# A change to a kernel

A Trainium2 kernel in raw Bass for eight cores. Each change is traced through the code before it is run; then its result is given, and at the end why.

## The inputs

From the reference program:

~~~python
D_MODEL = 1024
BATCH = 8
SEQ = 2048
DEPTH = 2
HEAD_DIM = 64
HEADS_PER_GROUP = 4
DILATION_PATTERNS = ((128, 1), (512, 4), (2048, 16))
N_DIL_GROUPS = len(DILATION_PATTERNS)
N_ATTN_HEADS = N_DIL_GROUPS * HEADS_PER_GROUP
ATTN_WIDTH = N_ATTN_HEADS * HEAD_DIM
ATTN_OUT_WIDTH = HEADS_PER_GROUP * HEAD_DIM
POOL_WINDOWS = (2, 4, 8, 16)
POOL_GROUP_WIDTH = 128
POOL_WIDTH = len(POOL_WINDOWS) * POOL_GROUP_WIDTH
N_BRANCHES = 2
IN_WIDTH = 3 * ATTN_WIDTH + POOL_WIDTH + N_BRANCHES * D_MODEL
N_BUCKETS = 32
MAX_DISTANCE = 1024
N_EXPERT_GROUPS = 8
EXPERTS_PER_GROUP = 8
N_EXPERTS = N_EXPERT_GROUPS * EXPERTS_PER_GROUP
TOP_K_IN_GROUP = 2
D_EXPERT = 512
MOE_BLOCK = 128
EPS = 1e-6
NEG_INF = -1e30
def setup_inputs(seed: int = 0) -> dict:
    key = jax.random.key(seed)
    ks = jax.random.split(key, 16)
    f32 = jnp.float32
    nrm = lambda k, shape, fan_in: jax.random.normal(k, shape, f32) * (fan_in ** -0.5)
    return {
        "x": jax.random.normal(ks[0], (BATCH, SEQ, D_MODEL), f32),
        "rel_bias": jax.random.normal(ks[1], (N_BUCKETS, N_ATTN_HEADS), f32) * 0.3,
        "norm_mix_g": 1.0 + 0.02 * jax.random.normal(ks[2], (DEPTH, D_MODEL), f32),
        "w_in": nrm(ks[3], (DEPTH, D_MODEL, IN_WIDTH), D_MODEL),
        "pool_w": nrm(ks[4], (DEPTH, len(POOL_WINDOWS), POOL_GROUP_WIDTH, POOL_GROUP_WIDTH), POOL_GROUP_WIDTH),
        "pool_scale": 1.0 + 0.1 * jax.random.normal(ks[5], (DEPTH, POOL_WIDTH), f32),
        "w_proj_attn": nrm(ks[6], (DEPTH, ATTN_OUT_WIDTH, D_MODEL), ATTN_OUT_WIDTH),
        "w_proj_pool": nrm(ks[7], (DEPTH, POOL_WIDTH, D_MODEL), POOL_WIDTH),
        "w_out": nrm(ks[8], (DEPTH, D_MODEL, D_MODEL), D_MODEL),
        "norm_ffn_g": 1.0 + 0.02 * jax.random.normal(ks[9], (DEPTH, D_MODEL), f32),
        "w_router_group": nrm(ks[10], (DEPTH, D_MODEL, N_EXPERT_GROUPS), D_MODEL),
        "w_router_expert": nrm(ks[11], (DEPTH, N_EXPERT_GROUPS, D_MODEL, EXPERTS_PER_GROUP), D_MODEL),
        "w_gate_e": nrm(ks[12], (DEPTH, N_EXPERTS, D_MODEL, D_EXPERT), D_MODEL),
        "w_up_e": nrm(ks[13], (DEPTH, N_EXPERTS, D_MODEL, D_EXPERT), D_MODEL),
        "w_down_e": nrm(ks[14], (DEPTH, N_EXPERTS, D_EXPERT, D_MODEL), D_EXPERT),
        "norm_final_g": 1.0 + 0.02 * jax.random.normal(ks[15], (D_MODEL,), f32),
    }
~~~

## The kernel

This version passes the check below. Parts that the changes do not touch are left out, as marked.

~~~python
import math
import numpy as np
import concourse.bass as bass
import concourse.mybir as mybir
from concourse.bass_utils import run_bass_kernel_spmd
F32 = mybir.dt.float32
BF16 = mybir.dt.bfloat16
I32 = mybir.dt.int32
ALU = mybir.AluOpType
AF = mybir.ActivationFunctionType
AX = mybir.AxisListType
S_ = 2048
D = 1024
NT = 16
# ... lines 15 to 26 stand in the diff
def tok_slice(dil, sub, blk):
    st = sub + dil * 128 * blk
# ... lines 29 to 41 left out
        for step in range(1, NATT + 1):
# ... lines 43 to 48 left out
def build():
# ... lines 50 to 56 left out
    w_out_d = dt("w_out", [2, D, D])
    wr_d = dt("wr", [2, D, 72])
    wg_d = dt("w_gate_e", [2, 64, D, 512])
    wu_d = dt("w_up_e", [2, 64, D, 512])
    wd_d = dt("w_down_e", [2, 64, 512, D])
    gvec_d = dt("gvec", [128, 5, D])
# ... lines 63 to 70 stand in the diff
        if name not in sems:
            sems[name] = nc.alloc_semaphore(name)
        return sems[name]
    base = (nc.sbuf_base + 63) // 64 * 64
    def at(name, shape, d, off):
        return nc.alloc_sbuf_tensor_at(name, shape, d, offset=base + off)
    h = at("h", [128, NT, D], F32, 0)
# ... lines 78 to 90 stand in the diff
    A0 = P0 + 49152
    wh = [at("wh%d" % i, [128, 8, 3, 128], BF16, A0 + 6144 * i) for i in range(2)]
    qA0 = [at("qA0_%d" % i, [128, S_], BF16, A0 + 12288 + 4096 * i) for i in range(2)]
    q0B = [at("q0B_%d" % i, [128, S_], BF16, A0 + 20480 + 4096 * i) for i in range(2)]
    kAB = [at("kAB%d" % i, [128, S_], BF16, A0 + 28672 + 4096 * i) for i in range(2)]
# ... lines 96 to 106 left out
    wpa = at("wpa", [128, 4, D], BF16, Q0)
    wpp = at("wpp", [128, 4, D], BF16, Q0 + 8192)
    wo = at("wo", [128, 8, D], BF16, Q0 + 16384)
    wgt = [at("wgt%d" % i, [128, 8, 2, 128], BF16, Q0 + 32768 + 4096 * i) for i in range(2)]
    g0 = at("g0", [128, 512], F32, Q0 + 40960)
    g1 = at("g1", [128, 512], F32, Q0 + 43008)
# ... lines 113 to 146 stand in the diff
    Tb = [Bx[i][:].bitcast(BF16).rearrange("p (c n) -> p c n", c=8) for i in range(2)]
    sc_banks = [B[2], B[3], Bx[0]]
    pv_banks = [B[4], B[5], Bx[1]]
    ident = cf[:, C_ID:C_ID + 128]
    tri = cf[:, C_TRI:C_TRI + 128]
    ones = cf[:, C_ONE:C_ONE + 128]
    sel65 = cf[:, C_SEL:C_SEL + 64]
    iota64 = cf[:, C_IOTA:C_IOTA + 64]
    xtk = lambda tt: xnT[:, tt // 2, (tt % 2) * 1024:(tt % 2) * 1024 + 1024]
    sA = lambda j: smA[:, j, :]
    bc = lambda ap2, n: ap2.unsqueeze(2).to_broadcast([128, NT, n])
    order = list(attn_order())
# ... lines 159 to 166 stand in the diff
    def phase_end(eng, me):
        phase_no[me] += 1
# ... lines 169 to 173 left out
        for tt in range(NT):
# ... lines 175 to 180 left out
    def pe_attn(e, l):
        n_pp = 0
        e.wait_ge(sem("attn_clear"), 7 * (l + 1))
        for kind, a, b in order:
# ... lines 185 to 211 left out
            else:
                hd, u = a, b
                _, sub, blk, kts = units[u]
# ... lines 215 to 253 left out
        for k, what in enumerate(POOL_ORDER):
# ... lines 255 to 268 left out
    def pe_gate(e, l):
        for nm in ("wpa", "wpp", "wo"):
            e.wait_ge(sem(nm), 16 * (l + 1))
        for tb in range(4):
            tsl = slice(tb * 512, (tb + 1) * 512)
            for dc in range(8):
                it = tb * 8 + dc
                G = l * 32 + it
# ... lines 277 to 295 left out
                if dc > 0:
                    e.wait_ge(sem("gate_s1"), G)
# ... lines 298 to 301 left out
            for i in range(8):
                ti, nh = i // 2, i % 2
# ... lines 304 to 317 left out
    def pe_router(e, l):
        e.wait_ge(sem("wr"), 16 * (l + 1))
        for tt in range(NT):
            e.wait_ge(sem("xf"), l * NT + tt + 1)
            for half in range(2):
                if tt >= 2:
                    e.wait_ge(sem("xfT_act" if half == 0 else "xfT_dve"), l * NT + tt - 1)
                bk = 2 + 2 * (tt % 2) + half
                for c4 in range(4):
                    c = half * 4 + c4
                    t = e.transpose(out=B[bk][:, c4 * 128:(c4 + 1) * 128], in_=xf2[tt % 2][:, c * 128:(c + 1) * 128],
                                    identity=ident)
                t.then_inc(sem("xf_tp"), 1)
            if tt > 0:
# ... lines 332 to 337 stand in the diff
                o = B[half][:, t8 * 64:(t8 + 1) * 64]
# ... lines 339 to 395 stand in the diff
        for l in range(2):
            pe_norm(e, l)
# ... lines 398 to 410 left out
    def act_stats(e, n):
        for tt in range(NT):
            if n == 0:
                e.wait_ge(sem("h_in%d" % tt), 16)
            if tt >= 2:
                e.wait_ge(sem("ssq"), n * NT + tt - 1)
            e.activation(out=junk[tt % 2][:], in_=h[:, tt, :], func=AF.Square,
                         accum_out=ssq[:, tt:tt + 1]).then_inc(sem("ssq"), 1)
        e.wait_ge(sem("var"), n + 1)
        e.activation(out=rstd[:], in_=rstd[:], func=AF.Sqrt).then_inc(sem("root"), 1)
    def act_norm(e, l):
        for tt in range(0, NT, 2):
            e.wait_ge(sem("xn_tp"), l * NT + tt + 1)
            e.copy(out=xnT[:, :, tt * 128:(tt + 1) * 128], in_=Tb[0]).then_inc(sem("xnT_act"), 1)
    def act_attn(e, l):
        e.wait_ge(sem("attn_clear"), 7 * (l + 1))
        n_pp = 0
        for kind, a, b in order:
            if kind == "proj":
# ... lines 430 to 432 left out
                if i < 4:
# ... lines 434 to 436 left out
                    e.activation(out=q0B[p % 2][64:128, tsl], in_=pp[64:128, :], func=AF.Copy,
                                 scale=0.125).then_inc(sem("q_out"), 1)
# ... lines 439 to 447 left out
    def act_denom(e, l):
        for i in range(16):
# ... lines 450 to 454 left out
            e.activation(out=rec[0:64, :], in_=rec[0:64, :], func=AF.Exp, scale=-1.0).then_inc(sem("rec"), 1)
    def act_pool(e, l):
        e.wait_ge(sem("u_clear"), 2 * (l + 1))
        e.wait_ge(sem("pscale"), 16)
        for k, what in enumerate(POOL_ORDER):
# ... lines 460 to 462 left out
            for tb in range(4):
# ... lines 464 to 466 left out
                else:
                    t = e.activation(out=mixedT[:, g, tb * 512:(tb + 1) * 512], in_=B[tb][:], func=AF.Copy,
                                     scale=pscale[:, l * 4 + g:l * 4 + g + 1])
                t.then_inc(sem("pool_out"), 1)
    def act_gate(e, l):
        for it in range(32):
            G = l * 32 + it
            e.wait_ge(sem("gate_g0"), G + 1)
            if it > 0:
                e.wait_ge(sem("gate_t1"), G)
            e.activation(out=g0[:], in_=B[2][:], func=AF.Sigmoid).then_inc(sem("gate_s0"), 1)
            e.wait_ge(sem("gate_g1"), G + 1)
            if it > 0:
                e.wait_ge(sem("gate_t2"), G)
            e.activation(out=g1[:], in_=B[3][:], func=AF.Sigmoid).then_inc(sem("gate_s1"), 1)
    def act_router(e, l):
        for tt in range(NT):
# ... lines 484 to 486 left out
            e.copy(out=xfT2[tt % 2][:, 0:4, :],
                   in_=B[2 + 2 * (tt % 2)][:].rearrange("p (a b) -> p a b", a=4)).then_inc(sem("xfT_act"), 1)
        e.wait_ge(sem("t8"), l + 1)
# ... lines 490 to 519 stand in the diff
            act_norm(e, l)
            phase_end(e, "act")
# ... lines 522 to 530 left out
            act_router(e, l)
            phase_end(e, "act")
# ... lines 533 to 538 stand in the diff
        return t.then_inc(sem("dve"), 1)
    def after_step(e):
        e.wait_ge(sem("dve"), steps[0])
    def dve_rstd(e, n):
        e.wait_ge(sem("ssq"), (n + 1) * NT)
        e.tensor_scalar(out=rstd[:], in0=ssq[:], scalar1=1.0 / D, scalar2=1e-6, op0=ALU.mult,
                        op1=ALU.add).then_inc(sem("var"), 1)
        e.wait_ge(sem("root"), n + 1)
        step(e.reciprocal(out=rstd[:], in_=rstd[:]))
        after_step(e)
        e.wait_ge(sem("gv"), 16 * (n + 1))
# ... lines 550 to 552 left out
    def dve_norm(e, l):
        for tt in range(NT):
# ... lines 555 to 557 left out
            if tt % 2 == 1:
                e.wait_ge(sem("xn_tp"), l * NT + tt + 1)
                e.tensor_copy(out=xnT[:, :, tt * 128:(tt + 1) * 128], in_=Tb[1]).then_inc(sem("xnT_dve"), 1)
    def dve_attn(e, l):
        e.wait_ge(sem("attn_clear"), 7 * (l + 1))
        n_pp = 0
        for kind, a, b in order:
# ... lines 565 to 577 left out
            else:
                hd, u = a, b
                _, sub, blk, kts = units[u]
# ... lines 581 to 614 left out
    def dve_gate(e, l):
        for tb in range(4):
            for dc in range(8):
                it = tb * 8 + dc
                G = l * 32 + it
                e.wait_ge(sem("gate_pa"), G + 1)
                e.wait_ge(sem("gate_s0"), G + 1)
                e.tensor_tensor(out=t1[:], in0=g0[:], in1=B[0][:], op=ALU.mult).then_inc(sem("gate_t1"), 1)
                e.wait_ge(sem("gate_pb"), G + 1)
                e.wait_ge(sem("gate_s1"), G + 1)
                e.tensor_tensor(out=t2[:], in0=g1[:], in1=B[1][:], op=ALU.mult).then_inc(sem("gate_t2"), 1)
                e.wait_ge(sem("gate_t2"), G + 1)
                if dc == 0 and tb > 0:
                    e.wait_ge(sem("wo_mm"), l * 32 + tb * 8)
                e.tensor_tensor(out=yT[:, dc, :], in0=t1[:], in1=t2[:], op=ALU.add).then_inc(sem("gate_y"), 1)
                e.wait_ge(sem("gate_y"), G + 1)
            for i in range(8):
                tt, nsl = tb * 4 + i // 2, slice(i % 2 * 512, (i % 2 + 1) * 512)
                e.wait_ge(sem("wo_mm"), l * 32 + tb * 8 + i + 1)
                e.tensor_tensor(out=h[:, tt, nsl], in0=h[:, tt, nsl], in1=B[i % 4][:], op=ALU.add).then_inc(sem("resid"), 1)
    def dve_logits(e, l, tt):
        e.wait_ge(sem("logit"), l * NT + tt + 1)
        e.tensor_copy(out=lgA[:, tt, :], in_=B[tt % 2][:, 0:72]).then_inc(sem("logit_out"), 1)
    def dve_router(e, l):
        T = NT
        for tt in range(NT):
            if tt >= 2:
                e.wait_ge(sem("xf_tp"), 2 * (l * NT + tt - 1))
                e.wait_ge(sem("xtok"), l * NT + tt - 1)
            dve_norm_tile(e, tt, xf2[tt % 2][:]).then_inc(sem("xf"), 1)
# ... lines 645 to 647 left out
            e.tensor_copy(out=xfT2[tt % 2][:, 4:8, :],
                          in_=B[3 + 2 * (tt % 2)][:].rearrange("p (a b) -> p a b", a=4)).then_inc(sem("xfT_dve"), 1)
            if tt > 0:
# ... lines 651 to 656 stand in the diff
        e.tensor_tensor(out=t8A[:], in0=lgA[:, :, 0:8], in1=bc(sA(0), 8), op=ALU.subtract).then_inc(sem("t8"), 1)
        e.wait_ge(sem("t8_exp"), l + 1)
        step(e.tensor_reduce(out=sA(2), in_=t8A[:], axis=AX.X, op=ALU.add))
        after_step(e)
        step(e.reciprocal(out=sA(3), in_=sA(2)))
        step(e.tensor_scalar(out=t8A[:], in0=ohgA[:], scalar1=-1.0, scalar2=1e9, op0=ALU.add, op1=ALU.mult))
        after_step(e)
        step(e.tensor_tensor(out=emA[:].rearrange("p t (g e) -> p t g e", g=8),
                             in0=lgA[:, :, 8:72].rearrange("p t (g e) -> p t g e", g=8),
                             in1=t8A[:].unsqueeze(3).to_broadcast([128, T, 8, 8]), op=ALU.add))
        after_step(e)
        step(e.tensor_reduce(out=sA(4), in_=emA[:], axis=AX.X, op=ALU.max))
        after_step(e)
        step(e.tensor_tensor(out=oh1A[:], in0=emA[:], in1=bc(sA(4), 64), op=ALU.is_equal))
        after_step(e)
        step(e.scalar_tensor_tensor(out=em2A[:], in0=oh1A[:], scalar=-1e9, in1=emA[:], op0=ALU.mult, op1=ALU.add))
        after_step(e)
        step(e.tensor_reduce(out=sA(5), in_=em2A[:], axis=AX.X, op=ALU.max))
        after_step(e)
        step(e.tensor_tensor(out=oh2A[:], in0=em2A[:], in1=bc(sA(5), 64), op=ALU.is_equal))
        e.tensor_tensor(out=sA(6), in0=sA(5), in1=sA(4), op=ALU.subtract).then_inc(sem("gap"), 1)
        e.wait_ge(sem("gap_exp"), l + 1)
        step(e.tensor_scalar(out=sA(8), in0=sA(7), scalar1=1.0, scalar2=None, op0=ALU.add))
        after_step(e)
        step(e.reciprocal(out=sA(9), in_=sA(8)))
        after_step(e)
        step(e.tensor_tensor(out=sA(10), in0=sA(9), in1=sA(3), op=ALU.mult))
# ... lines 684 to 744 stand in the diff
        for l in range(2):
# ... lines 746 to 762 left out
        for tt in range(NT):
# ... lines 764 to 783 left out
    def pool_gate(e, l):
# ... lines 785 to 788 left out
        for it in range(32):
            dc = it % 8
            if it >= 2:
                e.wait_ge(sem("gate_g1"), l * 32 + it - 1)
# ... lines 793 to 849 stand in the diff
            pool_pool(e, l)
# ... lines 851 to 857 left out
    def sp_gv(e, n):
        e.dma_start(out=gv[:], in_=gvec_d[:, n, :]).then_inc(sem("gv"), 16)
    def sp_program(e):
        e.dma_start(out=cf[:], in_=cf_d).then_inc(sem("cf"), 16)
        e.dma_start(out=pscale[:], in_=pscale_d).then_inc(sem("pscale"), 16)
        for tt in range(NT):
            e.dma_start(out=h[:, tt, :], in_=x_d[tt * 128:(tt + 1) * 128, :]).then_inc(sem("h_in%d" % tt), 16)
        for l in range(2):
# ... lines 866 to 896 stand in the diff
            e.wait_ge(sem("ob"), tt + 1)
# ... lines 898 to 916 left out
def _host_consts(rel_bias):
    kk = np.arange(128)[:, None]
# ... lines 919 to 928 left out
    cf = np.zeros((128, C_N), np.float32)
# ... lines 930 to 933 left out
    for g, w in enumerate(POOLW):
        e = np.ones(16, np.float32)
        for i in range(8):
            cnt = min(i + w - w // 2, S_) - max(i - w // 2, 0)
            e[i] = w / cnt
            ii = S_ - 8 + i
            cnt = min(ii + w - w // 2, S_) - max(ii - w // 2, 0)
# ... lines 941 to 946 stand in the diff
           w_router_group, w_router_expert, w_gate_e, w_up_e, w_down_e, norm_final_g, _cores=8):
    f = lambda a: np.ascontiguousarray(np.asarray(a, dtype=np.float32))
    x = f(x)
    rel_bias = f(rel_bias)
    biasT, cf = _host_consts(rel_bias)
    gvec = np.stack([f(norm_mix_g)[0], f(norm_ffn_g)[0], f(norm_mix_g)[1], f(norm_ffn_g)[1], f(norm_final_g)], 0)
    gvec = np.ascontiguousarray(np.broadcast_to(gvec[None], (128, 5, D)))
    pscale = np.ascontiguousarray(f(pool_scale).reshape(2, 4, 128).transpose(2, 0, 1).reshape(128, 8))
    wre = f(w_router_expert).transpose(0, 2, 1, 3).reshape(2, D, 64)
    wr = np.ascontiguousarray(np.concatenate([f(w_router_group), wre], axis=2))
# ... lines 957 to 971 left out
~~~

## The check

Each version is built for the chip and then run in the instruction-level simulator with its race detector on. The run must end, and the outputs must be finite and agree with the reference within bounds. A version can fail by a data race, a semaphore race, a deadlock, NaN or inf, wrong values, a read of memory that it has not written, or a refusal by the build. The simulator fills memory that was never written with NaN and refuses most reads of bytes that still belong to an earlier tile.

## Change 1, to the kernel above

~~~diff
--- before.py
+++ after.py
@@ -15,12 +15,15 @@
 INW = 4864
 CAPG = 384
 CAPE = 128
+NOV = 31
+NCOL = 96
 NEGM = -30000.0
 GROUPS = ((1, 0), (4, 1), (16, 2))
 POOLW = (2, 4, 8, 16)
 C_ID, C_TRI, C_ONE, C_IOTA, C_EDGE, C_SEL = 0, 128, 256, 384, 768, 832
-C_N = 896
-NSLOT, NPRE = 8, 4
+C_ID2, C_P2, C_I2K = 896, 928, 929
+C_N = 993
+NSLOT, NPRE = 9, 4
 NPROJ, NATT = 24, 32
 def bias_index(h, ty):
     return h * 3 + ty if h < 8 else 24 + (h - 8)
@@ -63,8 +66,8 @@
     pscale_d = dt("pscale", [128, 8])
     bias_d = dt("biasT", [128, 28, 128])
     cf_d = dt("cf32", [128, C_N])
-    xg_d = dt("xg_scr", [64 * CAPE, D], BF16, kind="Internal")
-    yg_d = dt("yg_scr", [64 * CAPE, D], BF16, kind="Internal")
+    xt_d = dt("xt_scr", [S_, D], BF16, kind="Internal")
+    y2_d = dt("y2_scr", [2 * S_, D], BF16, kind="Internal")
     out_d = dt("out", [S_, D], kind="ExternalOutput")
     sems = {}
     def sem(name):
@@ -78,13 +81,13 @@
     xnT = at("xnT", [128, 8, S_], BF16, 65536)
     biasT = at("biasT_s", [128, 28, 128], BF16, 98304)
     cf = at("cf", [128, C_N], F32, 105472)
-    gv = at("gv", [128, D], F32, 109056)
-    pscale = at("pscale_s", [128, 8], F32, 113152)
-    identb = at("identb", [128, 128], BF16, 113216)
-    ssq = at("ssq", [128, NT], F32, 113472)
-    rstd = at("rstd", [128, NT], F32, 113536)
-    P0 = 115712
-    junk = [at("junk0", [128, D], BF16, 113600), at("junk1", [128, D], BF16, P0 + 95040)]
+    gv = at("gv", [128, D], F32, 109504)
+    pscale = at("pscale_s", [128, 8], F32, 113600)
+    identb = at("identb", [128, 128], BF16, 113664)
+    ssq = at("ssq", [128, NT], F32, 113920)
+    rstd = at("rstd", [128, NT], F32, 113984)
+    P0 = 116096
+    junk = [at("junk0", [128, D], BF16, 114048), at("junk1", [128, D], BF16, P0 + 94656)]
     xnb = [at("xnb%d" % i, [128, D], BF16, P0 + 2048 * i) for i in range(2)]
     oT = at("oT", [128, 4, S_], BF16, P0)
     accO = at("accO", [128, 4, S_], F32, P0 + 16384)
@@ -113,34 +116,58 @@
     t1 = at("t1", [128, 512], F32, Q0 + 45056)
     t2 = at("t2", [128, 512], F32, Q0 + 47104)
     yT = at("yT", [128, 8, 512], BF16, Q0 + 49152)
-    desti = at("desti", [128, NT, 2], I32, P0)
-    cwt = at("cwt", [128, NT, 2], F32, P0 + 128)
-    wslot = [at("ws%d" % i, [128, 4096], BF16, P0 + 256 + 8192 * i) for i in range(NSLOT)]
-    R0 = P0 + 256 + 8192 * NPRE
-    destf = at("destf", [128, NT, 2], F32, R0)
-    wr = at("wr_s", [128, 8, 72], F32, R0 + 128)
-    xf2 = [at("xf%d" % i, [128, D], F32, R0 + 2432 + 4096 * i) for i in range(2)]
-    xfT2 = [at("xfT%d" % i, [128, 8, 128], F32, R0 + 10624 + 4096 * i) for i in range(2)]
-    lgA = at("lgA", [128, NT, 72], F32, R0 + 18816)
-    ohgA = at("ohgA", [128, NT, 8], F32, R0 + 23424)
-    t8A = at("t8A", [128, NT, 8], F32, R0 + 23936)
-    R1 = R0 + 24448
-    emA = at("emA", [128, NT, 64], F32, R1)
-    em2A = at("em2A", [128, NT, 64], F32, R1 + 4096)
-    oh1A = at("oh1A", [128, NT, 64], F32, R1 + 8192)
-    oh2A = at("oh2A", [128, NT, 64], F32, R1 + 12288)
-    ohEA = at("ohEA", [128, NT, 64], F32, R1 + 16384)
-    t64A = at("t64A", [128, NT, 64], F32, R1 + 20480)
-    csA = at("csA", [128, NT, 64], F32, R1 + 24576)
-    rankA = at("rankA", [128, NT, 64], F32, R1 + 28672)
-    smA = at("smA", [128, 16, NT], F32, R1 + 32768)
-    E0 = P0 + 256 + 8192 * NSLOT
-    xe = [at("xe%d" % i, [128, D], BF16, E0 + 2048 * i) for i in range(2)]
-    xeT = [at("xeT%d" % i, [128, 8, 128], BF16, E0 + 4096 + 2048 * i) for i in range(2)]
-    sil = [at("sil%d" % i, [128, 512], F32, E0 + 8192 + 2048 * i) for i in range(2)]
-    hw = [at("hw%d" % i, [128, 512], BF16, E0 + 12288 + 1024 * i) for i in range(2)]
-    ye = [at("ye%d" % i, [128, D], BF16, E0 + 14336 + 2048 * i) for i in range(2)]
-    gy = [at("gy%d" % i, [128, D], BF16, E0 + 18432 + 2048 * i) for i in range(3)]
+    xix = at("xix", [128, NCOL], I32, P0)
+    yix = at("yix", [128, NCOL], I32, P0 + 384)
+    cws = at("cws", [128, NCOL], F32, P0 + 768)
+    wix = at("wix", [128, 32], I32, P0 + 1152)
+    wslot = [at("ws%d" % i, [128, 4096], BF16, P0 + 1536 + 8192 * (i + i // 4) if i < 8 else 65536) for i in range(NSLOT)]
+    wov = [at("wov%d" % i, [128, 4096], BF16, 73728 + 8192 * i) for i in range(3)]
+    XE0 = P0 + 1536 + 8192 * NPRE
+    R0 = XE0 + 8192
+    wr = at("wr_s", [128, 8, 72], F32, R0)
+    XF0 = R0 + 2304
+    xf2 = [at("xf%d" % i, [128, D], F32, XF0 + 4096 * i) for i in range(2)]
+    xfT2 = [at("xfT%d" % i, [128, 8, 128], F32, XF0 + 8192 + 4096 * i) for i in range(2)]
+    emA = at("emA", [128, NT, 64], F32, XF0)
+    em2A = at("em2A", [128, NT, 64], F32, XF0 + 4096)
+    t64A = at("t64A", [128, NT, 64], F32, XF0 + 8192)
+    csA = at("csA", [128, NT, 64], F32, XF0 + 12288)
+    ohr = [at("ohr%d" % k, [128, NT, 128], F32, XF0 + 8192 * k) for k in range(2)]
+    lgA = at("lgA", [128, NT, 72], F32, XF0 + 16384)
+    ohgA = at("ohgA", [128, NT, 8], F32, XF0 + 20992)
+    t8A = at("t8A", [128, NT, 8], F32, XF0 + 21504)
+    R1 = XF0 + 22016
+    oh1A = at("oh1A", [128, NT, 64], F32, R1)
+    oh2A = at("oh2A", [128, NT, 64], F32, R1 + 4096)
+    ohEA = at("ohEA", [128, NT, 64], F32, R1 + 8192)
+    val = [at("val%d" % k, [128, NT, 2, NCOL], F32, R1 + 12288 * k) for k in range(2)]
+    ovc = at("ovc", [128, 32, 64], F32, R1 + 12288)
+    R2 = R1 + 24576
+    smA = at("smA", [128, 12, NT], F32, R2)
+    code = at("code", [128, 2, NT], F32, R2 + 768)
+    codei = at("codei", [128, 2 * NT], I32, R2 + 896)
+    ri = at("ri", [128, 2 * NT], I32, R2 + 1024)
+    qi = at("qi", [128, 2 * NT], I32, R2 + 1152)
+    ei = at("ei", [128, 2 * NT], I32, R2 + 1280)
+    oi = at("oi", [128, 2 * NT], I32, R2 + 1408)
+    rf = at("rf", [128, 2 * NT], F32, R2 + 1536)
+    colf = at("colf", [128, 2 * NT], F32, R2 + 1664)
+    tmp32 = [at("tmp32_%d" % i, [128, 32], F32, R2 + 1792 + 128 * i) for i in range(3)]
+    cnti = at("cnti", [128, 64], I32, R2 + 2176)
+    nov = at("nov", [128, 64], F32, R2 + 2432)
+    ovend = at("ovend", [128, 64], F32, R2 + 2688)
+    tab = at("tab", [128, 64], F32, R2 + 2944)
+    zero64 = at("zero64", [128, 64], F32, R2 + 3200)
+    t96 = at("t96", [128, NCOL], F32, R2 + 3456)
+    y96 = at("y96", [128, NCOL], F32, R2 + 3840)
+    assert R2 + 4224 <= 212800
+    xe = [at("xe%d" % i, [128, D], BF16, XE0 + 2048 * i) for i in range(4)]
+    E0 = P0 + 1536 + 8192 * 9
+    xeT = [at("xeT%d" % i, [128, 8, 128], BF16, E0 + 2048 * i) for i in range(2)]
+    sil = [at("sil%d" % i, [128, 512], F32, E0 + 4096 + 2048 * i) for i in range(2)]
+    hw = [at("hw%d" % i, [128, 512], BF16, E0 + 8192 + 1024 * i) for i in range(2)]
+    ye = [at("ye%d" % i, [128, D], BF16, E0 + 10240 + 2048 * i) for i in range(3)]
+    yt = [at("yt%d" % i, [128, 2, D], BF16, 73728 + 4096 * i) for i in range(4)]
     ob = [at("ob%d" % i, [128, D], F32, P0 + 4096 * i) for i in range(2)]
     B = [nc.alloc_psum_tensor("ps_B%d" % i, [128, 512], F32) for i in range(6)]
     Bx = [nc.alloc_psum_tensor("ps_Bx%d" % i, [128, 512], F32) for i in range(2)]
@@ -159,8 +186,20 @@
     units = [(hd,) + u for hd in range(12) for u in attn_units(hd)]
     def wview(m):
         return wslot[m % NSLOT][:].rearrange("p (c n) -> p c n", c=4 if m % 3 == 2 else 8)
+    blocks = []
+    for ex_ in range(64):
+        blocks.append(("main", ex_, ex_))
+        if ex_ % 2 == 1 and ex_ // 2 < NOV:
+            blocks.append(("over", ex_ // 2, 64 + ex_ // 2))
+    NBLK = len(blocks)
+    place = {b[2]: i for i, b in enumerate(blocks)}
+    def block_weight(i, j):
+        kind, n, _ = blocks[i]
+        if kind == "main":
+            return wview(3 * n + j)
+        return wov[j][:].rearrange("p (c n) -> p c n", c=4 if j == 2 else 8)
     def w_loaded(l, m):
-        per = [len(range(s, 192, NSLOT)) for s in range(NSLOT)]
+        per = [len(range(s_, 192, NSLOT)) for s_ in range(NSLOT)]
         return 16 * (l * per[m % NSLOT] + m // NSLOT + 1)
     ENGINES = ("pe", "act", "dve", "pool", "sp")
     phase_no = {e: 0 for e in ENGINES}
@@ -332,6 +371,8 @@
                 pe_logits(e, l, tt - 1)
         pe_logits(e, l, NT - 1)
         e.wait_ge(sem("onehots"), l + 1)
+        e.matmul(out=B[2][:, 0:64], lhsT=ones, rhs=csA[:, NT - 1, :], start=True, stop=False)
+        e.matmul(out=B[2][:, 0:64], lhsT=ones, rhs=ohEA[:, NT - 1, :], start=False, stop=True).then_inc(sem("count_mm"), 1)
         for half in range(2):
             for t8 in range(8):
                 tt = half * 8 + t8
@@ -339,57 +380,69 @@
                 e.matmul(out=o, lhsT=tri, rhs=ohEA[:, tt, :], start=True, stop=False)
                 t = e.matmul(out=o, lhsT=ones, rhs=csA[:, tt, :], start=False, stop=True)
             t.then_inc(sem("rank_mm"), 1)
+        for i in range(32):
+            e.wait_ge(sem("val"), l * 32 + i + 1)
+            t = e.matmul(out=B[3][:, 0:2 * NCOL], lhsT=ohr[i // NT][:, i % NT, :],
+                         rhs=val[i // NT][:, i % NT, :, :].rearrange("p a b -> p (a b)"), start=(i == 0), stop=(i == 31))
+        t.then_inc(sem("slots_mm"), 1)
     def bank(i):
         return B[i % 6]
-    def pe_expert_b(e, l, ex):
-        X = l * 64 + ex
-        n = dn_bank(ex)
+    def up_bank(i):
+        return 0 if i == 0 else 4 * i - 2
+    def dn_bank(i):
+        return 4 * i + 4 if i < NBLK - 1 else 4 * i + 2
+    bank_use = {}
+    for i_ in range(NBLK):
+        bank_use[up_bank(i_)] = ("sil", i_)
+        bank_use[up_bank(i_) + 1] = ("hw", i_)
+        bank_use[dn_bank(i_)] = ("ye0", i_)
+        bank_use[dn_bank(i_) + 1] = ("ye1", i_)
+    def wait_bank(e, l, n):
+        if n >= 6:
+            what, i = bank_use[n - 6]
+            e.wait_ge(sem(what), l * NBLK + i + 1)
+    def wait_weight(e, l, i, j):
+        kind, n, _ = blocks[i]
+        if kind == "main":
+            e.wait_ge(sem("ws%d" % ((3 * n + j) % NSLOT)), w_loaded(l, 3 * n + j))
+        else:
+            e.wait_ge(sem("wov%d" % j), 16 * (l * NOV + n + 1))
+    def pe_down(e, l, i):
+        X = l * NBLK + i
+        n = dn_bank(i)
+        w = block_weight(i, 2)
         e.wait_ge(sem("hw"), X + 1)
-        e.wait_ge(sem("ws%d" % ((3 * ex + 2) % NSLOT)), w_loaded(l, 3 * ex + 2))
+        wait_weight(e, l, i, 2)
         for nh in range(2):
             wait_bank(e, l, n + nh)
             for fc in range(4):
-                t = e.matmul(out=bank(n + nh)[:], lhsT=hw[ex % 2][:, fc * 128:(fc + 1) * 128],
-                             rhs=wview(3 * ex + 2)[:, fc, nh * 512:(nh + 1) * 512], start=(fc == 0), stop=(fc == 3))
+                t = e.matmul(out=bank(n + nh)[:], lhsT=hw[i % 2][:, fc * 128:(fc + 1) * 128],
+                             rhs=w[:, fc, nh * 512:(nh + 1) * 512], start=(fc == 0), stop=(fc == 3))
             t.then_inc(sem("down%d" % nh), 1)
-    def up_bank(ex):
-        return 0 if ex == 0 else 4 * ex - 2
-    def dn_bank(ex):
-        return 4 * ex + 4 if ex < 63 else 4 * 63 + 2
-    bank_use = {}
-    for ex_ in range(64):
-        bank_use[up_bank(ex_)] = ("sil", ex_)
-        bank_use[up_bank(ex_) + 1] = ("hw", ex_)
-        bank_use[dn_bank(ex_)] = ("ye0", ex_)
-        bank_use[dn_bank(ex_) + 1] = ("ye1", ex_)
-    def wait_bank(e, l, n):
-        if n >= 6:
-            what, ex = bank_use[n - 6]
-            e.wait_ge(sem(what), l * 64 + ex + 1)
     def pe_experts(e, l):
-        for ex in range(64):
-            k = ex % 2
-            X = l * 64 + ex
-            e.wait_ge(sem("xe%d" % k), 16 * (l * 32 + ex // 2 + 1))
-            if ex >= 2:
+        for i in range(NBLK):
+            k = i % 2
+            X = l * NBLK + i
+            e.wait_ge(sem("xe%d" % (i % 4)), 16 * (l * len(range(i % 4, NBLK, 4)) + i // 4 + 1))
+            if i >= 2:
                 e.wait_ge(sem("xeT"), X - 1)
             for c in range(8):
-                t = e.transpose(out=Tb[k][:, c, :], in_=xe[k][:, c * 128:(c + 1) * 128], identity=identb[:])
+                t = e.transpose(out=Tb[k][:, c, :], in_=xe[i % 4][:].rearrange("p (q c) -> p c q", c=8)[:, c, :], identity=identb[:])
             t.then_inc(sem("xe_tp"), 1)
             e.wait_ge(sem("xeT"), X + 1)
             for j in range(2):
-                m = 3 * ex + j
-                n = up_bank(ex) + j
+                n = up_bank(i) + j
+                w = block_weight(i, j).rearrange("p c (q f) -> p c f q", f=4)
                 wait_bank(e, l, n)
-                e.wait_ge(sem("ws%d" % (m % NSLOT)), w_loaded(l, m))
+                wait_weight(e, l, i, j)
                 for fc in range(4):
                     for c in range(8):
-                        t = e.matmul(out=bank(n)[:, fc * 128:(fc + 1) * 128], lhsT=wview(m)[:, c, fc * 128:(fc + 1) * 128],
+                        t = e.matmul(out=bank(n)[:, fc * 128:(fc + 1) * 128], lhsT=w[:, c, fc, :],
                                      rhs=xeT[k][:, c, :], start=(c == 0), stop=(c == 7))
                 t.then_inc(sem("gate_mm" if j == 0 else "up_mm"), 1)
-            if ex > 0:
-                pe_expert_b(e, l, ex - 1)
-        pe_expert_b(e, l, 63)
+            if i > 0:
+                pe_down(e, l, i - 1)
+        pe_down(e, l, NBLK - 1)
     def pe_program(e):
         e.wait_ge(sem("identb"), 1)
         e.wait_ge(sem("biasT"), 16)
@@ -490,30 +543,26 @@
         e.activation(out=t8A[:], in_=t8A[:], func=AF.Exp).then_inc(sem("t8_exp"), 1)
         e.wait_ge(sem("gap"), l + 1)
         e.activation(out=sA(7), in_=sA(6), func=AF.Exp).then_inc(sem("gap_exp"), 1)
-        for half in range(2):
-            e.wait_ge(sem("rank_mm"), l * 2 + half + 1)
-            e.copy(out=rankA[:, half * 8:(half + 1) * 8, :],
-                   in_=B[half][:].rearrange("p (a c) -> p a c", c=64)).then_inc(sem("rank"), 1)
     def act_experts(e, l):
-        for ex in range(65):
-            if ex < 64:
-                X = l * 64 + ex
-                k = ex % 2
+        for i in range(NBLK + 1):
+            if i < NBLK:
+                X = l * NBLK + i
+                k = i % 2
                 e.wait_ge(sem("xe_tp"), X + 1)
-                if ex >= 2:
+                if i >= 2:
                     e.wait_ge(sem("up_mm"), X - 1)
                 e.copy(out=xeT[k][:], in_=Tb[k]).then_inc(sem("xeT"), 1)
                 e.wait_ge(sem("gate_mm"), X + 1)
-                if ex >= 2:
+                if i >= 2:
                     e.wait_ge(sem("hw"), X - 1)
-                e.activation(out=sil[k][:], in_=bank(up_bank(ex))[:], func=AF.Silu).then_inc(sem("sil"), 1)
-            if ex > 0:
-                X = l * 64 + ex - 1
-                k = (ex - 1) % 2
+                e.activation(out=sil[k][:], in_=bank(up_bank(i))[:], func=AF.Silu).then_inc(sem("sil"), 1)
+            if i > 0:
+                X = l * NBLK + i - 1
+                c = blocks[i - 1][2]
                 e.wait_ge(sem("down0"), X + 1)
-                if ex >= 3:
-                    e.wait_ge(sem("yg%d" % k), 16 * (l * 32 + (ex - 1) // 2))
-                e.copy(out=ye[k][:, 0:512], in_=bank(dn_bank(ex - 1))[:]).then_inc(sem("ye0"), 1)
+                wait_ye(e, l, i - 1)
+                e.activation(out=ye[(i - 1) % 3][:, 0:512], in_=bank(dn_bank(i - 1))[:], func=AF.Copy,
+                             scale=cws[:, c:c + 1]).then_inc(sem("ye0"), 1)
     def act_program(e):
         for l in range(2):
             act_stats(e, 2 * l)
@@ -533,6 +582,9 @@
             act_experts(e, l)
             phase_end(e, "act")
         act_stats(e, 4)
+    def wait_ye(e, l, i):
+        if i >= 3:
+            e.wait_ge(sem("ys%d" % (i % 3)), 16 * (l * len(range(i % 3, NBLK, 3)) + i // 3))
     steps = [0]
     def step(t):
         steps[0] += 1
@@ -651,6 +703,7 @@
                 dve_logits(e, l, tt - 1)
         dve_logits(e, l, NT - 1)
         e.wait_ge(sem("logit_out"), (l + 1) * NT)
+        e.wait_ge(sem("xtok"), (l + 1) * NT)
         step(e.tensor_reduce(out=sA(0), in_=lgA[:, :, 0:8], axis=AX.X, op=ALU.max))
         after_step(e)
         step(e.tensor_tensor(out=ohgA[:], in0=lgA[:, :, 0:8], in1=bc(sA(0), 8), op=ALU.is_equal))
@@ -684,61 +737,104 @@
         after_step(e)
         step(e.tensor_tensor(out=sA(11), in0=sA(10), in1=sA(7), op=ALU.mult))
         step(e.tensor_tensor(out=ohEA[:], in0=oh1A[:], in1=oh2A[:], op=ALU.add))
-        e.wait_ge(sem("cs_clear"), l + 1)
+        step(e.memset(csA[:, 0, :], 0.0))
         for tt in range(1, NT):
             after_step(e)
             step(e.tensor_tensor(out=csA[:, tt, :], in0=csA[:, tt - 1, :], in1=ohEA[:, tt - 1, :], op=ALU.add))
         after_step(e)
-        e.tensor_copy(out=t64A[:, 0, 0:1], in_=csA[:, 15, 0:1]).then_inc(sem("onehots"), 1)
+        e.memset(zero64[:], 0.0).then_inc(sem("onehots"), 1)
         e.wait_ge(sem("onehots"), l + 1)
-        e.wait_ge(sem("rank"), 2 * (l + 1))
+        e.wait_ge(sem("count_mm"), l + 1)
+        step(e.tensor_scalar(out=cnti[:], in0=B[2][:, 0:64], scalar1=127.0, scalar2=None, op0=ALU.add))
+        after_step(e)
+        step(e.tensor_scalar(out=cnti[:], in0=cnti[:], scalar1=7, scalar2=None, op0=ALU.logical_shift_right))
+        after_step(e)
+        step(e.tensor_scalar(out=nov[:], in0=cnti[:], scalar1=-1.0, scalar2=0.0, op0=ALU.add, op1=ALU.max))
+        after_step(e)
+        step(e.tensor_tensor_scan(out=ovend[:], data0=nov[:], data1=zero64[:], initial=0.0, op0=ALU.add, op1=ALU.add))
+        after_step(e)
+        step(e.tensor_tensor(out=tab[:], in0=ovend[:], in1=nov[:], op=ALU.subtract))
+        after_step(e)
+        step(e.scalar_tensor_tensor(out=tab[:], in0=tab[:], scalar=131072.0, in1=cf[:, C_I2K:C_I2K + 64], op0=ALU.mult, op1=ALU.add))
+        after_step(e)
+        for half in range(2):
+            e.wait_ge(sem("rank_mm"), l * 2 + half + 1)
+            step(e.tensor_tensor(out=emA[:, half * 8:(half + 1) * 8, :], in0=B[half][:].rearrange("p (a c) -> p a c", c=64),
+                                 in1=tab[:].unsqueeze(1).to_broadcast([128, 8, 64]), op=ALU.add))
+        after_step(e)
         for k, ohk in ((0, oh1A), (1, oh2A)):
-            step(e.tensor_tensor(out=t64A[:], in0=ohk[:], in1=rankA[:], op=ALU.mult))
+            step(e.tensor_tensor(out=t64A[:], in0=ohk[:], in1=emA[:], op=ALU.mult))
             after_step(e)
-            step(e.tensor_reduce(out=sA(12 + k), in_=t64A[:], axis=AX.X, op=ALU.add))
+            step(e.tensor_reduce(out=code[:, k, :], in_=t64A[:], axis=AX.X, op=ALU.add))
             after_step(e)
-            step(e.tensor_tensor(out=t64A[:], in0=ohk[:], in1=iota64.unsqueeze(1).to_broadcast([128, T, 64]), op=ALU.mult))
-            after_step(e)
-            step(e.tensor_reduce(out=sA(14 + k), in_=t64A[:], axis=AX.X, op=ALU.add))
-            after_step(e)
-            step(e.scalar_tensor_tensor(out=destf[:, :, k], in0=sA(14 + k), scalar=float(CAPE), in1=sA(12 + k),
-                                        op0=ALU.mult, op1=ALU.add))
-            step(e.tensor_scalar(out=sA(1), in0=sA(12 + k), scalar1=float(CAPE), scalar2=1e6, op0=ALU.is_ge, op1=ALU.mult))
-            after_step(e)
-            step(e.tensor_tensor(out=destf[:, :, k], in0=destf[:, :, k], in1=sA(1), op=ALU.add))
-            after_step(e)
-            step(e.tensor_scalar(out=sA(1), in0=sA(12 + k), scalar1=float(CAPE), scalar2=None, op0=ALU.is_lt))
-            after_step(e)
-            step(e.tensor_tensor(out=cwt[:, :, k], in0=sA(10 + k), in1=sA(1), op=ALU.mult))
-            after_step(e)
-        e.tensor_copy(out=desti[:], in_=destf[:]).then_inc(sem("desti"), 1)
-    def dve_expert_b(e, l, ex):
-        X = l * 64 + ex
-        k = ex % 2
+        step(e.tensor_copy(out=codei[:], in_=code[:].rearrange("p a b -> p (a b)")))
+        after_step(e)
+        step(e.tensor_scalar(out=ri[:], in0=codei[:], scalar1=127, scalar2=None, op0=ALU.bitwise_and))
+        step(e.tensor_scalar(out=qi[:], in0=codei[:], scalar1=7, scalar2=15, op0=ALU.logical_shift_right, op1=ALU.bitwise_and))
+        step(e.tensor_scalar(out=ei[:], in0=codei[:], scalar1=11, scalar2=63, op0=ALU.logical_shift_right, op1=ALU.bitwise_and))
+        step(e.tensor_scalar(out=oi[:], in0=codei[:], scalar1=17, scalar2=None, op0=ALU.logical_shift_right))
+        after_step(e)
+        step(e.tensor_copy(out=rf[:], in_=ri[:]))
+        step(e.tensor_tensor(out=tmp32[0][:], in0=oi[:], in1=qi[:], op=ALU.add))
+        after_step(e)
+        step(e.scalar_tensor_tensor(out=tmp32[1][:], in0=tmp32[0][:], scalar=63.0, in1=ei[:], op0=ALU.add, op1=ALU.subtract))
+        after_step(e)
+        step(e.scalar_tensor_tensor(out=tmp32[2][:], in0=qi[:], scalar=0.0, in1=tmp32[1][:], op0=ALU.is_gt, op1=ALU.mult))
+        after_step(e)
+        step(e.tensor_tensor(out=colf[:], in0=tmp32[2][:], in1=ei[:], op=ALU.add))
+        after_step(e)
+        for i in range(32):
+            k, tt = i // NT, i % NT
+            iot = cf[:, C_IOTA:C_IOTA + 128]
+            e.tensor_scalar(out=ohr[k][:, tt, :], in0=iot, scalar1=rf[:, i:i + 1], scalar2=None, op0=ALU.is_equal)
+            e.tensor_scalar(out=val[k][:, tt, 0, :], in0=iot[:, 0:NCOL], scalar1=colf[:, i:i + 1],
+                            scalar2=cf[:, C_ID2 + i:C_ID2 + i + 1], op0=ALU.is_equal, op1=ALU.mult)
+            e.tensor_scalar(out=val[k][:, tt, 1, :], in0=iot[:, 0:NCOL], scalar1=colf[:, i:i + 1],
+                            scalar2=sA(10 + k)[:, tt:tt + 1], op0=ALU.is_equal, op1=ALU.mult).then_inc(sem("val"), 1)
+        e.wait_ge(sem("slots_mm"), l + 1)
+        step(e.tensor_scalar(out=t96[:], in0=B[3][:, 0:NCOL], scalar1=0.0, scalar2=1.0e6, op0=ALU.is_equal, op1=ALU.mult))
+        step(e.tensor_copy(out=cws[:], in_=B[3][:, NCOL:2 * NCOL]))
+        after_step(e)
+        step(e.scalar_tensor_tensor(out=yix[:], in0=B[3][:, 0:NCOL], scalar=-1.0, in1=t96[:], op0=ALU.add, op1=ALU.add))
+        after_step(e)
+        e.tensor_scalar(out=xix[:], in0=yix[:], scalar1=1, scalar2=None, op0=ALU.logical_shift_right).then_inc(sem("slots"), 1)
+        e.wait_ge(sem("slots"), l + 1)
+        step(e.tensor_tensor(out=ovc[:], in0=ovend[:].unsqueeze(1).to_broadcast([128, 32, 64]),
+                             in1=cf[:, C_IOTA:C_IOTA + 32].unsqueeze(2).to_broadcast([128, 32, 64]), op=ALU.is_le))
+        after_step(e)
+        step(e.tensor_reduce(out=tmp32[0][:], in_=ovc[:], axis=AX.X, op=ALU.add))
+        after_step(e)
+        step(e.tensor_scalar(out=tmp32[1][:], in0=tmp32[0][:], scalar1=63.5, scalar2=1.0e6, op0=ALU.is_gt, op1=ALU.mult))
+        after_step(e)
+        step(e.scalar_tensor_tensor(out=tmp32[2][:], in0=tmp32[0][:], scalar=128.0, in1=tmp32[1][:], op0=ALU.mult, op1=ALU.add))
+        after_step(e)
+        e.tensor_scalar(out=wix[:], in0=tmp32[2][:], scalar1=cf[:, C_P2:C_P2 + 1], scalar2=float(l * 8192),
+                        op0=ALU.add, op1=ALU.add).then_inc(sem("wix"), 1)
+    def dve_down(e, l, i):
+        X = l * NBLK + i
+        c = blocks[i][2]
         e.wait_ge(sem("down1"), X + 1)
-        if ex >= 2:
-            e.wait_ge(sem("yg%d" % k), 16 * (l * 32 + ex // 2))
-        e.tensor_copy(out=ye[k][:, 512:1024], in_=bank(dn_bank(ex) + 1)[:]).then_inc(sem("ye1"), 1)
+        wait_ye(e, l, i)
+        e.tensor_scalar(out=ye[i % 3][:, 512:1024], in0=bank(dn_bank(i) + 1)[:], scalar1=cws[:, c:c + 1], scalar2=None,
+                        op0=ALU.mult).then_inc(sem("ye1"), 1)
     def dve_experts(e, l):
-        for ex in range(64):
-            X = l * 64 + ex
-            k = ex % 2
+        for i in range(NBLK):
+            X = l * NBLK + i
+            k = i % 2
             e.wait_ge(sem("sil"), X + 1)
             e.wait_ge(sem("up_mm"), X + 1)
-            if ex >= 2:
+            if i >= 2:
                 e.wait_ge(sem("down1"), X - 1)
-            e.tensor_tensor(out=hw[k][:], in0=sil[k][:], in1=bank(up_bank(ex) + 1)[:], op=ALU.mult).then_inc(sem("hw"), 1)
-            if ex > 0:
-                dve_expert_b(e, l, ex - 1)
-        dve_expert_b(e, l, 63)
-        for i in range(32):
-            tt, k = i // 2, i % 2
-            G = l * 32 + i
-            e.wait_ge(sem("gy%d" % (i % 3)), 16 * (l * len(range(i % 3, 32, 3)) + i // 3 + 1))
-            if k == 1:
-                e.wait_ge(sem("comb"), G)
-            e.scalar_tensor_tensor(out=h[:, tt, :], in0=gy[i % 3][:], scalar=cwt[:, tt, k:k + 1], in1=h[:, tt, :],
-                                   op0=ALU.mult, op1=ALU.add).then_inc(sem("comb"), 1)
+            e.tensor_tensor(out=hw[k][:], in0=sil[k][:], in1=bank(up_bank(i) + 1)[:], op=ALU.mult).then_inc(sem("hw"), 1)
+            if i > 0:
+                dve_down(e, l, i - 1)
+        dve_down(e, l, NBLK - 1)
+        for tt in range(NT):
+            G = l * 2 * NT + 2 * tt
+            e.wait_ge(sem("yt%d" % (tt % 4)), 16 * (l * 4 + tt // 4 + 1))
+            e.tensor_tensor(out=h[:, tt, :], in0=h[:, tt, :], in1=yt[tt % 4][:, 0, :], op=ALU.add).then_inc(sem("comb"), 1)
+            e.wait_ge(sem("comb"), G + 1)
+            e.tensor_tensor(out=h[:, tt, :], in0=h[:, tt, :], in1=yt[tt % 4][:, 1, :], op=ALU.add).then_inc(sem("comb"), 1)
     def dve_program(e):
         e.wait_ge(sem("cf"), 16)
         e.tensor_copy(out=identb[:], in_=ident).then_inc(sem("identb"), 1)
@@ -793,57 +889,78 @@
             for t_ in range(2):
                 e.dma_start(out=wgt[it % 2][:, :, t_, :], in_=wgates[:, :, t_, dc * 128:(dc + 1) * 128]).then_inc(sem("wgt%d" % (it % 2)), 16)
     def pool_weight(e, l, m):
-        src = (wg_d, wu_d, wd_d)[m % 3][l, m // 3].rearrange("(c p) n -> p c n", p=128)
+        src = (wg_d, wu_d, wd_d)[m % 3][l, m // 3].rearrange("(p c) n -> p c n", p=128)
         e.dma_start(out=wview(m), in_=src).then_inc(sem("ws%d" % (m % NSLOT)), 16)
     def pool_router(e, l):
         for m in range(NPRE):
             pool_weight(e, l, m)
-        e.memset(csA[:, 0, :], 0.0).then_inc(sem("cs_clear"), 1)
+        for i in range(4):
+            e.memset(xe[i][:], 0.0).then_inc(sem("xe_clear"), 1)
         for tt in range(NT):
             e.wait_ge(sem("xf"), l * NT + tt + 1)
             e.tensor_copy(out=xtk(tt), in_=xf2[tt % 2][:]).then_inc(sem("xtok"), 1)
-        e.wait_ge(sem("desti"), l + 1)
-    bc_reg = nc.gpsimd.alloc_register("bc_reg")
+        e.wait_ge(sem("xe_clear"), 4 * (l + 1))
+        e.wait_ge(sem("slots"), l + 1)
+    xt_bound = nc.gpsimd.alloc_register("xt_bound")
+    y2_bound = nc.gpsimd.alloc_register("y2_bound")
+    w_bound = nc.gpsimd.alloc_register("w_bound")
+    def pool_rows(e, l, i):
+        c = blocks[i][2]
+        if i >= 4:
+            e.wait_ge(sem("xe_tp"), l * NBLK + i - 3)
+        e.indirect_dma_start(out=xe[i % 4][:], out_offset=None, in_=xt_d,
+                             in_offset=bass.IndirectOffsetOnAxis(ap=xix[:, c:c + 1], axis=0),
+                             bounds_check=xt_bound, oob_is_err=False).then_inc(sem("xe%d" % (i % 4)), 16)
+    def pool_over_weights(e, l, j):
+        if j > 0:
+            e.wait_ge(sem("down1"), l * NBLK + place[64 + j - 1] + 1)
+        for n, w_d in enumerate((wg_d, wu_d, wd_d)):
+            rows = w_d.rearrange("l e (p c) n -> (l e p) (c n)", p=128)
+            e.indirect_dma_start(out=wov[n][:], out_offset=None, in_=rows,
+                                 in_offset=bass.IndirectOffsetOnAxis(ap=wix[:, j:j + 1], axis=0),
+                                 bounds_check=w_bound, oob_is_err=False).then_inc(sem("wov%d" % n), 16)
+    def pool_store(e, l, i):
+        c = blocks[i][2]
+        e.wait_ge(sem("ye0"), l * NBLK + i + 1)
+        e.wait_ge(sem("ye1"), l * NBLK + i + 1)
+        e.indirect_dma_start(out=y2_d, out_offset=bass.IndirectOffsetOnAxis(ap=yix[:, c:c + 1], axis=0),
+                             in_=ye[i % 3][:], in_offset=None, bounds_check=y2_bound,
+                             oob_is_err=False).then_inc(sem("ys%d" % (i % 3)), 16)
     def pool_experts(e, l):
-        e.wait_ge(sem("xtok"), (l + 1) * NT)
-        e.wait_ge(sem("xg_init"), 16 * 64)
-        for i in range(32):
-            tt, k = i // 2, i % 2
-            if i >= 8:
-                e.wait_ge(sem("xgs%d" % (i % 8)), 16 * (l * 4 + i // 8))
-            e.indirect_dma_start(out=xg_d, out_offset=bass.IndirectOffsetOnAxis(ap=desti[:, tt, k:k + 1], axis=0),
-                                 in_=xtk(tt), in_offset=None, bounds_check=bc_reg,
-                                 oob_is_err=False).then_inc(sem("xgs%d" % (i % 8)), 16)
+        for i in range(3):
+            pool_rows(e, l, i)
         for m in range(NPRE, NSLOT):
             pool_weight(e, l, m)
         for i in range(3):
-            e.memset(gy[i][:], 0.0).then_inc(sem("gy_clear"), 1)
-        for ex in range(65):
-            if ex < 64:
+            e.memset(wov[i][:], 0.0).then_inc(sem("wov_clear"), 1)
+        e.wait_ge(sem("wix"), l + 1)
+        e.wait_ge(sem("wov_clear"), 3 * (l + 1))
+        pool_over_weights(e, l, 0)
+        for i in range(NBLK + 2):
+            if i + 3 < NBLK:
+                pool_rows(e, l, i + 3)
+            if i < NBLK and blocks[i][0] == "main":
                 for j in range(2):
-                    if 3 * ex + j + NSLOT < 192:
-                        e.wait_ge(sem("gate_mm" if j == 0 else "up_mm"), l * 64 + ex + 1)
-                        pool_weight(e, l, 3 * ex + j + NSLOT)
-            if ex > 0 and 3 * ex - 1 + NSLOT < 192:
-                e.wait_ge(sem("down1"), l * 64 + ex)
-                pool_weight(e, l, 3 * ex - 1 + NSLOT)
-        e.wait_ge(sem("gy_clear"), 3 * (l + 1))
-        e.wait_ge(sem("yg0"), 16 * 32 * (l + 1))
-        e.wait_ge(sem("yg1"), 16 * 32 * (l + 1))
-        for i in range(32):
-            tt, k = i // 2, i % 2
-            if i >= 3:
-                e.wait_ge(sem("comb"), l * 32 + i - 2)
-            e.indirect_dma_start(out=gy[i % 3][:, :], out_offset=None, in_=yg_d,
-                                 in_offset=bass.IndirectOffsetOnAxis(ap=desti[:, tt, k:k + 1], axis=0),
-                                 bounds_check=bc_reg, oob_is_err=False).then_inc(sem("gy%d" % (i % 3)), 16)
+                    m = 3 * blocks[i][1] + j + NSLOT
+                    if m < 192:
+                        e.wait_ge(sem("gate_mm" if j == 0 else "up_mm"), l * NBLK + i + 1)
+                        pool_weight(e, l, m)
+            if 0 < i <= NBLK:
+                kind, n, _ = blocks[i - 1]
+                if kind == "main" and 3 * n + 2 + NSLOT < 192:
+                    e.wait_ge(sem("down1"), l * NBLK + i)
+                    pool_weight(e, l, 3 * n + 2 + NSLOT)
+                if kind == "over" and n + 1 < NOV:
+                    pool_over_weights(e, l, n + 1)
+            if i >= 2:
+                pool_store(e, l, i - 2)
     def pool_program(e):
-        e.reg_mov(bc_reg, 64 * CAPE - 1)
+        e.reg_mov(xt_bound, S_ - 1)
+        e.reg_mov(y2_bound, 2 * S_ - 1)
+        e.reg_mov(w_bound, 2 * 64 * 128 - 1)
         e.dma_start(out=biasT[:], in_=bias_d).then_inc(sem("biasT"), 16)
         for l in range(2):
             phase_end(e, "pool")
-            if l == 0:
-                e.memset(junk[0][:], 0.0).then_inc(sem("junk_clear"), 1)
             pool_attn(e, l)
             phase_end(e, "pool")
             phase_end(e, "pool")
@@ -866,31 +983,24 @@
             sp_gv(e, 2 * l)
             e.wait_ge(sem("gv"), 16 * (2 * l + 1))
             phase_end(e, "sp")
-            if l == 0:
-                e.wait_ge(sem("junk_clear"), 1)
-                for a_ in range(64):
-                    e.dma_start(out=xg_d[a_ * 128:(a_ + 1) * 128, :], in_=junk[0][:]).then_inc(sem("xg_init"), 16)
-                e.wait_ge(sem("xg_init"), 16 * 64)
             phase_end(e, "sp")
             phase_end(e, "sp")
             phase_end(e, "sp")
             phase_end(e, "sp")
             sp_gv(e, 2 * l + 1)
             e.dma_start(out=wr[:], in_=wr_d[l].rearrange("(c p) n -> p c n", p=128)).then_inc(sem("wr"), 16)
+            for tt in range(NT):
+                e.wait_ge(sem("xtok"), l * NT + tt + 1)
+                e.dma_start(out=xt_d[tt * 128:(tt + 1) * 128, :], in_=xtk(tt)).then_inc(sem("xt%d" % (tt % 3)), 16)
+            for i in range(3):
+                e.wait_ge(sem("xt%d" % i), 16 * (l + 1) * len(range(i, NT, 3)))
             phase_end(e, "sp")
-            for i in range(8):
-                e.wait_ge(sem("xgs%d" % i), 16 * 4 * (l + 1))
-            for ex in range(65):
-                if ex < 64:
-                    k = ex % 2
-                    if ex >= 2:
-                        e.wait_ge(sem("xe_tp"), l * 64 + ex - 1)
-                    e.dma_start(out=xe[k][:], in_=xg_d[ex * CAPE:(ex + 1) * CAPE, :]).then_inc(sem("xe%d" % k), 16)
-                if ex > 0:
-                    k = (ex - 1) % 2
-                    e.wait_ge(sem("ye0"), l * 64 + ex)
-                    e.wait_ge(sem("ye1"), l * 64 + ex)
-                    e.dma_start(out=yg_d[(ex - 1) * CAPE:ex * CAPE, :], in_=ye[k][:]).then_inc(sem("yg%d" % k), 16)
+            for i in range(3):
+                e.wait_ge(sem("ys%d" % i), 16 * (l + 1) * len(range(i, NBLK, 3)))
+            for tt in range(NT):
+                if tt >= 4:
+                    e.wait_ge(sem("comb"), l * 2 * NT + 2 * (tt - 3))
+                e.dma_start(out=yt[tt % 4][:], in_=y2_d[tt * 256:(tt + 1) * 256, :].rearrange("(p k) n -> p k n", k=2)).then_inc(sem("yt%d" % (tt % 4)), 16)
             phase_end(e, "sp")
         sp_gv(e, 4)
         for tt in range(NT):
@@ -941,6 +1051,10 @@
             e[8 + i] = w / cnt
         cf[:, C_EDGE + g * 16:C_EDGE + g * 16 + 16] = e[None, :]
     cf[64, C_SEL:C_SEL + 64] = 1.0
+    i = np.arange(32)[None, :]
+    cf[:, C_ID2:C_ID2 + 32] = 2 * (i % NT * 128 + kk) + i // NT + 1
+    cf[:, C_P2] = np.arange(128)
+    cf[:, C_I2K:C_I2K + 64] = 2048 * np.arange(64)[None, :]
     return biasT, cf
 _NC_CACHE = {}
 def kernel(x, rel_bias, norm_mix_g, w_in, pool_w, pool_scale, w_proj_attn, w_proj_pool, w_out, norm_ffn_g,
~~~

### Trace

1. Hunks in order.
- Constants: NOV=31, NCOL=96, C_N=993, NSLOT=9. `xg_d`/`yg_d` become `xt_d` [2048,1024] and `y2_d` [4096,1024].
- SBUF map: P0=116096, `junk1` moved; router and expert buffers relaid; `wslot[8]`, `wov`, `yt` put into the xnT range.
- Block list of 95 (64 main, 31 over).
- PE: `count_mm` in B[2], `slots_mm` in B[3], expert loop over blocks, permuted weight views.
- ACT: rank copy removed; `ye` scaled by `cws`.
- DVE: slot codes, one-hots, `xix`/`yix`/`wix`; two adds per tile into h.
- Pool: gathers, over weights, scatters. SP: `xt_d` stores, `yt` loads; xg_init removed.
- Host: three new constant fields.

2. Space in bytes. cf ends at 105472+3972=109444, below gv at 109504; gv to 113600, pscale to 113632, identb to 113920, rstd to 114048, junk0 to 116096=P0. XE0=150400, R0=158592, XF0=160896, R1=182912, R2=207488; `y96` ends at 211712. junk1 ends at 212800, as before the change. Whether the hidden attention buffers reach into the 384 bytes by which junk1 moved relative to P0 is not printed.

3. Aliases in the router phase. `junk1` (210752) overlaps `zero64`, `t96` and `y96`. DVE waits `ssq` for all 16 tiles before normalising, so the Square writes are over. emA/em2A lie on xf2, and t64A/csA on xfT2: are readers still active? DVE waits `xtok` (l+1)*NT, the added line, and `logit` for all tiles, which follows the PE transposes and matmuls. Closed.

4. `ohr[0]` lies on emA/em2A, `ohr[1]` on t64A/csA, `val[0]` on oh1A, oh2A and ohEA. PE reads csA and ohEA in rank and count matmuls; DVE waited on `rank_mm` l*2+2 and `count_mm` before the val loop. The DVE reads are behind `after_step`. `ovc` lies on `val[1]` and comes after `slots_mm`. Closed.

5. PSUM. B[2] holds the tile-14 transposes, read by ACT before logits 14, hence before `onehots`. B[3] likewise is read by DVE earlier. `rank_mm` half 0 lets DVE read B[0] while PE writes B[1]: different banks. The slots matmul writes 192 fp32 = 768 bytes of one bank, with start at i=0 and stop at 31. Closed.

6. Arithmetic. Count n gives `(n+127)>>7`, then max(that-1,0): 0→0, 128→0, 129→1. `tab` = 131072·o + 2048·e; adding rank<2048 keeps the fields apart. Total overflow is at most floor((4096-k)/128)=31 for k used experts, so the code stays below 2^24, exact in the fp32 VectorE. Column for q>0 is e+(o+q+63-e)=64+o+q-1, at most 94. A value 2·token+k+1 arrives by one-hot; `yix` subtracts 1; an empty slot gives 999999, and `xix` 499999, both out of bounds.

7. Operand legality. Shifts and ands take int32 in and out, with integer scalars. `yix` has one PSUM input and one SBUF input, so it keeps the one-PSUM-input rule. Both pointer scalars in val are F32. ACT Copy with a [128,1] scale is already in act_pool. GpSimd touches only SBUF and DRAM. The fp32-to-bf16 gather of weights is issued from GpSimd, where the Trainium skill puts casting DMAs.

8. Is `val` sound, with one increment after three DVE writes? The increment sits on the third. The Trainium skill (VectorE) calls this engine strict FIFO and says the next operation normally waits for the pipe to empty; start quadrants are all 0, so the held clause does not stretch this. It describes stale reads by a directly following operation, not by a waiter on a later operation's semaphore. This is probable rather than proved.

9. Weight views. xe column q*8+c goes to xeT partition q, chunk c; the weight view `(p c)` has row p*8+c. Gate column q*4+f yields partition q, chunk f; the down view has row p*4+c. They agree. Over rows `(l e p) (c n)` give index l*8192+e*128+p, matching `wix`; the bound 16383 is right. For unused j, the count is 64, so 1e6 is added.

10. Unwritten bytes. An out-of-bounds gather leaves its row alone: xe is cleared under `xe_clear`, wov under `wov_clear`, both waited before the gathers. Stale finite rows are multiplied by cws=0 and their stores skipped. Every token owns two columns below 95, so all 4096 rows of y2 are written before SP reads them.

11. Expert memory. Slots 0-3 take 117632..150400, xe to 158592, slots 4-7 to 191360=E0. `ye[2]` ends at 207744, over smA rows 0-3, unused by then. xeT reaches 195456 over `ovc` at 195200; ACT gets there only after the phase boundary that follows DVE's router work. Slot 8 and wov cover 65536..98304; SP waits all `xt` counts before its phase_end, so xtok reads are done.

12. Banks. up_bank 0,2,6,...,374; dn_bank 4,8,...,376, and 378 for block 94. Block 3 gate: n=10, waits bank 4, `ye0` of block 0. Block 50 down: n=204, waits bank 198, `sil` 50. Last n=379 waits 373: dn_bank(92)=372, so `ye1` 92. Consistent.

13. Deadlock question: does Pool wait on work behind its own later issue? Trip i: rows i+3 need `xe_tp` through i-1; a main trip needs gate_mm(i), which needs ye(i-3), thus store i-6, issued at trip i-4. down1(i-1) needs hw and sil of i-1. Store i-2 needs ye(i-2), thus store i-5, issued at trip i-3. Expert n+3 weights issue on expert n's trip; over j+1 follows over j. At trip 0, row 3 has no wait. At trips 95 and 96 stores 93 and 94 go out. No cycle.

14. Counts. ys: 32, 32, 31 per layer; block 3 waits 16 on ys0, matching store 0. xe: 24, 24, 24, 23; row 4 waits xe_tp 1. Slots: 22 loads for 0-2, 21 otherwise. wov: 16*(l*31+n+1). `comb` 2 per tile: yt for tt=4 waits 2, and tt=15 waits 24, the end of tile 11. In-flight xt DMAs share a semaphore, but only the full total is awaited.

15. yt lies over wov[0] and wov[1]. SP waits every `ys`, whose stores follow every down matmul, so the overwrite is ordered. `(p k)` puts row 2·token+k at partition token; h receives both.

16. Forecast: no fault followed from the printed lines. The riskiest new access is PE reading `ohr` and `val` under one increment, closed by `.then_inc(sem("val"), 1)` on the last write in FIFO order; the gathers over stale rows are closed by `xe_clear` and `wov_clear`. The remaining doubt is hidden junk1 neighbours and builder limits on the casting gather. A pass is expected.

Verdict before the run: it passes the check (chance of passing: 75 in 100).

### Result

The version passed the check. It also gave the right result on a Trainium2 chip.

## Why change 1 passed

A near version failed with a data race:

~~~text
RaceCondition: Single-core race (core 0)
WRITE(ws4_98) without proper synchronization with prior op WRITE(xe0_145) that updates xe0 to 16, but this WRITE only waited on xe0 >= 0. Both are SDMA packets (numbered per (queue, engine) ring, over the whole run, in the order their producers registered them): prior is packets on SWDGE queue 0 (qPoolDynamic) engines 0,1,2,3,4,5,6,7,8,9,10,11,12,13,14,15 (#92 on engine 0); current is packets on SWDGE queue 0 (qPoolDynamic) engines 0,1,2,3,4,5,6,7,8,9,10,11,12,13,14,15 (#95 on engine 0): same ring (engine 0), but no packet from #92 up to (not including) #95 carries DMB or WB, and a bit on the  [cut]
[cut]
~~~

From that version to this one:

~~~diff
--- before.py
+++ after.py
@@ -121,5 +121,5 @@
     cws = at("cws", [128, NCOL], F32, P0 + 768)
     wix = at("wix", [128, 32], I32, P0 + 1152)
-    wslot = [at("ws%d" % i, [128, 4096], BF16, P0 + 1536 + 8192 * i if i < 8 else 65536) for i in range(NSLOT)]
+    wslot = [at("ws%d" % i, [128, 4096], BF16, P0 + 1536 + 8192 * (i + i // 4) if i < 8 else 65536) for i in range(NSLOT)]
     wov = [at("wov%d" % i, [128, 4096], BF16, 73728 + 8192 * i) for i in range(3)]
     XE0 = P0 + 1536 + 8192 * NPRE
@@ -163,5 +163,5 @@
     assert R2 + 4224 <= 212800
     xe = [at("xe%d" % i, [128, D], BF16, XE0 + 2048 * i) for i in range(4)]
-    E0 = P0 + 1536 + 8192 * 8
+    E0 = P0 + 1536 + 8192 * 9
     xeT = [at("xeT%d" % i, [128, 8, 128], BF16, E0 + 2048 * i) for i in range(2)]
     sil = [at("sil%d" % i, [128, 512], F32, E0 + 4096 + 2048 * i) for i in range(2)]
~~~

The likeliest place to break was the Pool queue at the start of `pool_experts`: it issues `pool_rows` for blocks 0 to 2, then `pool_weight` for m=4 to 8, with no wait between.

What keeps these apart is the address `P0 + 1536 + 8192 * (i + i // 4)`. Slots 0-3 fill 117632..150400, the four `xe` tiles 150400..158592, and slot 4 starts at 158592. The second line, `E0 = P0 + 1536 + 8192 * 9`, moves `xeT` and its followers to 191360, where slot 7 now ends.

In the near version slot 4 stood at P0 + 1536 + 32768 = 150400, which is `XE0`. The weight load for m=4 therefore overwrote `xe0` while the gather of block 0 could still be writing. The message names that pair, WRITE(ws4_98) against WRITE(xe0_145), with packets #92 and #95 in one ring. Three gathers before the weight load fit that spacing.

The deciding rule is from a skill page and the message: the writes of two DMAs through one engine and queue are not ordered by their place in it. The message found no packet carrying DMB or WB between the two, and a wait on the first DMA's completion semaphore is an order that a kernel can ask for. Disjoint bytes remove the need.

The trace in hindsight. Step 11 decided it: "Slots 0-3 take 117632..150400, xe to 158592, slots 4-7 to 191360=E0" is the separation the near version lacked. It did not name the unordered gather and weight load.

Step 13 is false in part: "Expert n+3 weights issue on expert n's trip". Only gate and up do; the down weight issues on the next trip, under `blocks[i - 1]`, after `down1`. The absence of a cycle stands.

Step 11 also rested on the left-out body of `phase_end`, and step 8 on a reading it called "probable rather than proved". Step 8 also misplaces a citation: the VectorE page does not say strict FIFO; the PSUM and TensorE pages do. Its remark on start quadrants cuts the other way: equal quadrants leave an instruction unheld, and the VectorE page says that an instruction that is not held starts earlier. Step 1's "`junk1` moved" holds only relative to `P0`; its address is 210752 before and after. The pass covers the hidden neighbours of `junk1` and the casting gather's legality; the chip run gave the right result.

To carry over. When buffers are relaid and DMAs on one queue fill them without a wait between, compute the byte ranges of each pair in flight, since queue order does not order their writes.
